# A change to a kernel

A Trainium2 kernel in raw Bass. Each change is traced through the code before it is run; then its result is given, and at the end why.

## The inputs

From the reference program:

~~~python
D_MODEL = 1024
BATCH = 1
SEQ = 512
DEPTH = 2
DEC_BATCH = 8
DEC_SEQ = 4
PAST_LEN = 2048
PAGE_SIZE = 128
N_EVEN = (DEPTH + 1) // 2
N_ODD = DEPTH // 2
WINDOW = 128
ATTN_HEADS = 8
KV_HEADS = 2
HEAD_DIM = 64
ATTN_WIDTH = ATTN_HEADS * HEAD_DIM
KV_WIDTH = KV_HEADS * HEAD_DIM
ROT_DIM = HEAD_DIM // 4
ROPE_THETA = 500000.0
S5_GROUP = 16
S5_WIDTH = D_MODEL // 2
S5_GROUPS = S5_WIDTH // S5_GROUP
S5_STATE = 64
EVEN_IN = ATTN_WIDTH + 2 * KV_WIDTH + S5_WIDTH
EVEN_MIX = ATTN_WIDTH + S5_WIDTH
ML_HEADS = 8
ML_DV = D_MODEL // ML_HEADS
ML_DK = ML_DV // 2
ML_CHUNK = 64
ML_QK = ML_HEADS * ML_DK
ML_WIDTH = ML_HEADS * ML_DV
ODD_IN = 2 * ML_QK + 2 * ML_WIDTH + 2 * ML_HEADS
D_FF = -(-8 * D_MODEL // (3 * 256)) * 256
EPS = 1e-6
kernel_name = 'hybrid_swa_s5_mlstm_step'
~~~

The reference program's inputs, by name, type and shape:

~~~text
x_prompt: float32 [1, 512, 1024]
x_sample: float32 [8, 4, 1024]
cache_k: float32 [1, 8, 128, 2, 64]
cache_v: float32 [1, 8, 128, 2, 64]
state_ssm_re: float32 [1, 8, 32, 64]
state_ssm_im: float32 [1, 8, 32, 64]
state_mlstm_c: float32 [1, 8, 8, 64, 128]
state_mlstm_n: float32 [1, 8, 8, 64]
state_mlstm_m: float32 [1, 8, 8]
norm_mix: float32 [2, 1024]
norm_ffn: float32 [2, 1024]
w_in_even: float32 [1, 1024, 1280]
q_norm: float32 [1, 64]
k_norm: float32 [1, 64]
attn_sinks: float32 [1, 8]
s5_a_re: float32 [1, 32, 64]
s5_a_im: float32 [1, 32, 64]
s5_log_dt: float32 [1, 32, 64]
s5_b_re: float32 [1, 32, 64, 16]
s5_b_im: float32 [1, 32, 64, 16]
s5_c_re: float32 [1, 32, 16, 64]
s5_c_im: float32 [1, 32, 16, 64]
s5_d: float32 [1, 32, 16]
s5_w_glu: float32 [1, 512, 512]
s5_b_glu: float32 [1, 512]
w_out_even: float32 [1, 1024, 1024]
w_in_odd: float32 [1, 1024, 3088]
ml_b_i: float32 [1, 8]
ml_b_f: float32 [1, 8]
ml_out_norm: float32 [1, 1024]
w_out_odd: float32 [1, 1024, 1024]
w_gate: float32 [2, 1024, 2816]
w_up: float32 [2, 1024, 2816]
w_down: float32 [2, 2816, 1024]
~~~

## The kernel

This version passes the check below. Parts that the changes do not touch are left out, as marked.

~~~python
import numpy as np
import concourse.bass as bass
from concourse import mybir
from concourse.alu_op_type import AluOpType as ALU
F32 = mybir.dt.float32
F32R = mybir.dt.float32r
ACT = mybir.ActivationFunctionType
AX = mybir.AxisListType
P = 128
D = 1024
DC = D // P
LP = 512
NB, NT = 8, 4
LS = NB * NT
T = LP + LS
# ... lines 16 to 19 left out
QH, KVH = 8, 2
QG = QH // KVH
NH = QH + KVH
EVEN_IN = 1280
S5G, S5H, S5P = 32, 16, 64
NPAIR = S5G // 2
# ... lines 26 to 37 left out
def constant_tables():
# ... lines 39 to 41 left out
    cols = np.zeros((P, 2 * NH - 2), f)
# ... lines 43 to 50 left out
    swap = np.zeros((P, P), f)
# ... lines 52 to 79 left out
    st = np.arange(LS)
# ... lines 81 to 100 left out
    at, out = 0, {}
# ... lines 102 to 107 left out
        self.eng, self.count, self.open = eng, {}, {}
# ... lines 109 to 113 left out
    def sync(self):
        for name, sem in self.open.items():
            self.eng.wait_ge(sem, self.count[name])
        self.open = {}
class Region:
    def __init__(self, nc, at):
        self.nc, self.at = nc, at
# ... lines 121 to 127 left out
        self.nc, self.I, self.O, self.sems = nc, ins, outs, {}
        self.places, _ = table_places()
        self.ps = nc.alloc_psum_tensor("ps", [P, 8, 512], F32)
# ... lines 131 to 136 left out
        self.sq = r("sq", [P, T])
# ... lines 138 to 149 left out
        self.ident = self.table("ident")
# ... lines 151 to 179 left out
def chunk(t, m, cols=slice(None)):
# ... lines 181 to 191 left out
def load_panels(K, sp, g, dmas, start=0, end=None):
# ... lines 193 to 211 left out
def split_and_take(K, eng, g, split, evac=None, after=None, primed=False, peeled=0):
# ... lines 213 to 226 left out
        if after is not None and s in after.slots:
            split(K, eng, after, s, 0)
def multiply_panels(K, pe, g, ah, al, before_chunk=None, midway=None, unrolled=False, after_panel={}):
# ... lines 230 to 255 left out
def plain_dmas(K, w, kc, m_of=lambda s, i: i * 2 + s):
# ... lines 257 to 263 left out
def square_chunk(K, pool, m, before):
    if not (isinstance(before, int) and before == 0):
        pool.wait_ge(K.sem("summed"), before)
    pool.tensor_tensor(K.sq[:], chunk(K.resid, m), chunk(K.resid, m), ALU.mult).then_inc(K.sem("squared"), 1)
    pool.wait_ge(K.sem("squared"), before + 1)
    pool.tensor_tensor(K.ssum[:], K.ssum[:], K.sq[:], ALU.add).then_inc(K.sem("summed"), 1)
def clear_squares(K, pool, norm):
    if norm > 1:
        pool.wait_ge(K.sem("rms_sum"), norm - 1)
    pool.memset(K.ssum[:], 0.0).then_inc(K.sem("squares_cleared"), 1)
    pool.wait_ge(K.sem("squares_cleared"), norm)
def rms_pe(K, pe, norm):
    pe.wait_ge(K.sem("summed"), DC * norm)
# ... lines 277 to 279 left out
def rms_act(K, act, norm):
    act.wait_ge(K.sem("rms_sum"), norm)
    act.activation(halves(K.rstd[:]), K.ps[:, 6:8, 0:HT], ACT.Ln, scale=1.0 / D, bias=K.eps[:])\
        .then_inc(K.sem("rms_taken"), 1)
    act.wait_ge(K.sem("rms_taken"), norm)
    act.activation(K.rstd[:], K.rstd[:], ACT.Exp, scale=-0.5).then_inc(K.sem("rms_ready"), 1)
def split_x_hi(K, act, norm, chunks=range(DC)):
# ... lines 287 to 289 left out
def split_x_lo(K, dve, norm, chunks=range(DC)):
    for m in chunks:
        dve.wait_ge(K.sem("x_hi"), DC * norm + m + 1)
        dve.scalar_tensor_tensor(K.xl[:, m, :], K.resid[:, m, :], K.gains[:, norm, m:m + 1],
                                 K.xh[:, m, :].bitcast(F32), ALU.mult, ALU.subtract).then_inc(K.sem("x_lo"), 1)
def wait_x(K, pe, norm):
    return lambda k: pe.wait_ge(K.sem("x_lo"), DC * norm + k + 1)
# ... lines 297 to 350 left out
    B = K.ev = Product()
    r = Region(nc, K.scratch_at)
    area = r.at
    B.yh, B.yl = r("ev_yh", [P, DC, T], F32R), r("ev_yl", [P, DC, T], F32R)
    x = Region(nc, area)
    B.xs = Region(nc, area)("ev_xs", [P, 5, D])
    xi_at = x.at
    x_im = x("s5_x_i", [P, NPAIR, NSUB])
    B.X = [Region(nc, 24576 + 128 + T * 4)("s5_x_r", [P, NPAIR, NSUB]), x_im]
    e_at = x.at
    B.E = [x(f"s5_e_{c}", [P, NPAIR, P]) for c in "ri"]
    late = Region(nc, e_at)
    B.R = [late(f"s5_r_{c}", [P, NPAIR, NSUB]) for c in "ri"]
    B.decay = late("s5_decay", [P, NPAIR, NSUB])
    B.tp = late("s5_tp", [P, NPAIR, NSUB])
    B.rot = [x(f"s5_rot_{c}", [P, NPAIR, NSUB]) for c in "ri"]
    t_at = x.at
    B.f_tmp = x("s5_f_tmp", [P, NPAIR // 2, SUB + 1, S5H])
    B.XS = [x(f"s5_xs_{c}", [P, NPAIR, NB]) for c in "ri"]
# ... lines 370 to 372 left out
    B.kt, B.cos_q = late("s5_kt", [P, NPAIR // 4, P]), late("at_cos_q", [P, T])
    B.c_in = [early(f"s5_c_in_{c}", [P, 4, 2, S5P]) for c in "ri"]
    B.par_in = early("s5_par_in", [P, P])
    B.e_tmp = Region(nc, r.at)("s5_e_tmp", [P, NPAIR, SUB, S5H])
    B.proj = r("ev_proj", [P, NH // 2 + 1, T])
    f_at = r.at
    B.F = [r(f"s5_f_{c}", [P, NPAIR, SUB + 1, S5H]) for c in "ri"]
    g_at = r.at
    B.G = r("s5_g", [P, S5G, P])
    B.eb = [B.G[:, 0:NPAIR, :], B.G[:, NPAIR:2 * NPAIR, :]]
    u_at = r.at
    B.U = r("s5_u", [P, S5G, NB + NSUB + NB])
    early = Region(nc, u_at)
    B.b_in = [early(f"s5_b_in_{c}", [P, NPAIR, S5H]) for c in "ri"]
    B.gn = early("ev_gn", [4 * DC, P])
    h_at = r.at
    B.H = [r(f"s5_h_{c}", [P, NPAIR, NB + 1 + NSUB]) for c in "ri"]
    B.ub = Region(nc, h_at)("s5_ub", [P, 4, SUB * NS])
    early = Region(nc, h_at)
    B.junk, B.diag = early("ev_junk", [P, D]), early("ev_diag", [P, T])
    late = Region(nc, h_at)
    B.bbd = [late(f"s5_bbd_{c}", [P, NPAIR, 2 * S5H]) for c in "ri"]
    assert late.at <= r.at
    B.f_tmp2 = late("s5_f_tmp2", [P, NPAIR // 2, SUB + 1, S5H])
    assert late.at <= r.at
    B.pw = [r(f"s5_pw_{c}", [P, NPAIR, SUB + 1]) for c in "ri"]
    B.bb = [r(f"s5_bb_{c}", [P, NPAIR, S5H]) for c in "ri"]
    B.small, B.par = r("s5_small", [P, 18, NPAIR]), r("s5_par", [P, 3 * NPAIR])
    ct_at = r.at
    B.ct = [r(f"s5_ct_{c}", [P, NPAIR, S5H]) for c in "ri"]
    late = Region(nc, ct_at)
    B.h_nat = [late(f"s5_h_nat_{c}", [P, P]) for c in "ri"]
    B.fin_s = [late(f"s5_fin_s_{c}", [P, NB, NPAIR]) for c in "ri"]
    B.npw = r("s5_npw", [P, NPAIR, SUB + 1])
    B.fin_p, B.t8 = r("s5_fin_p", [P, 2, NPAIR]), r("s5_t8", [P, NPAIR, NB])
    B.d_in, B.b_glu = r("s5_d_in", [P, NPAIR // 4]), r("s5_b_glu_t", [P, 4])
    B.stat = r("ev_stat", [P, 5])
    B.g_qk, B.nsink, B.nsink_s = r("at_g_qk", [P, 2]), r("at_nsink", [P, QH]), r("at_nsink_s", [P, KVH])
    assert r.at <= 229368, r.at
    B.rot_tmp = K.ssum[:].rearrange("p t -> p t")[:, 0:LP].rearrange("p (j k) -> p j k", j=NPAIR)
    B.rot_w = K.sq[:, 0:5 * NPAIR].rearrange("p (x j a) -> p x j a", x=5, a=1)
    late = Region(nc, f_at)
    B.wg = late("s5_wg", [P, 4, 512])
    late = Region(nc, f_at + NPAIR * (SUB + 1) * S5H * 4)
    B.o_glu = [late(f"s5_o{x}", [P, T]) for x in range(2)]
    B.sg = [late(f"s5_sg{x}", [P, T]) for x in range(2)]
    assert late.at <= g_at
    B.up = [Region(nc, g_at + m * 4096)(f"s5_up{m}", [P, T]) for m in range(4)]
    y_at = [area + 4 * T * 4, area + 4 * T * 4 + 4096, area + 12 * T * 4, 24576 + 128 + T * 4]
    B.Y = [Region(nc, y_at[m])(f"s5_y{m}", [NS, SUB, P]) for m in range(4)]
    a = Region(nc, K.xh_at)
    B.kc, B.vc = a("at_kc", [P, NB, P]), a("at_vc", [P, NB, P])
    B.sband_in = Region(nc, a.at)("at_sband_in", [P, NB * WIN + LS])
    B.sband = a("at_sband", [P, NB * WIN + LS], F32R)
    B.qs, B.ptn = a("at_qs", [P, QG, LS]), [a(f"at_ptn{x}", [LS, P]) for x in range(2)]
    B.kc_in = Region(nc, a.at)("at_kc_in", [P, NB, P])
    B.pms = [a(f"at_ps{x}", [P, NB * WIN + LS]) for x in range(2)]
    B.pm = [Region(nc, a.at - 4224)("at_p0", [P, QG, 2 * P]), a("at_p1", [P, QG, 2 * P])]
    B.pts = [Region(nc, a.at + 4096 * x)(f"at_pts{x}", [P, NB, P]) for x in range(2)]
    B.pt = [a(f"at_pt{x}", [P, 2, 512]) for x in range(2)]
    assert a.at <= K.panels_at
    tails = [Region(nc, K.panels_at + n * FH * P * 4 + DC * P * 4) for n in range(6)]
    B.k_nat = [tails[0]("at_k_a", [P, 3, P]), tails[1]("at_k_b", [P, 2, P])]
    B.v_nat = [tails[2]("at_v_a", [P, 3, P]), tails[3]("at_v_b", [P, 2, P])]
    B.mx, B.nm = (tails[1]("at_" + n, [P, UN, QG]) for n in ("mx", "nm"))
    B.dk, B.es = (tails[3]("at_" + n, [P, UN, QG]) for n in ("dk", "es"))
    B.sw = [tails[4](f"at_swap_{n}", [P, P]) for n in "kq"]
    B.den, B.inv = tails[4]("at_den", [P, UN, QG]), tails[4]("at_inv", [P, 44])
    B.band_in = Region(nc, tails[5].at)("at_band_in", [P, 2 * P])
    B.band, B.identr = tails[5]("at_band", [P, 2 * P], F32R), tails[5]("at_identr", [P, P], F32R)
    tails = [Region(nc, K.panels_at + n * FH * P * 4 + DC * P * 4) for n in range(6)]
    B.c_sum, B.p_sum = tails[0]("s5_c_sum", [P, NPAIR, S5H]), tails[2]("s5_p_sum", [P, NPAIR, SUB + 1])
    B.b_dif, B.b_sum = (tails[n](f"s5_b_{m}", [P, NPAIR, S5H]) for n, m in ((1, "dif"), (3, "sum")))
    B.sq = Region(nc, 16512 + -(-K.places["head_back"][0] * 4 // 64) * 64)("at_sq", [P, T])
    B.u_d = nc.dram_tensor("u_scratch", [512, SUB * NS], F32, kind="Internal").ap()
    B.k_d = nc.dram_tensor("kernel_scratch", [S5H, S5G * P], F32, kind="Internal").ap()
def phase_even(K, block):
    nc, I, O, sem, ps, B = K.nc, K.I, K.O, K.sem, K.ps, K.ev
    proj, F, G, U, H, X, XS, E, R, rot, decay = B.proj, B.F, B.G, B.U, B.H, B.X, B.XS, B.E, B.R, B.rot, B.decay
    pw, npw, bb, ct, eb, sm = B.pw, B.npw, B.bb, B.ct, B.eb, small_rows(B.small)
    mx, nm, dk, es, den, pm, pt = B.mx, B.nm, B.dk, B.es, B.den, B.pm, B.pt
    g = K.g_even
    cols, swap, cos, sin = (K.table(x) for x in ("head_cols", "rope_swap", "rope_cos", "rope_sin"))
# ... lines 456 to 464 left out
    NORMED = (4, 0, 1, 2, 3)
# ... lines 466 to 494 left out
    def split_lo_of(dve, p):
        s, i = p % 2, p // 2
        dve.wait_ge(K.hi_ready[s], g.n[s] + i + 1)
        dve.tensor_tensor(K.wlo[s][:, 0:DC, :], K.wraw[s][:, 0:DC, :], K.whi[s][:, 0:DC, :].bitcast(F32),
                          ALU.subtract).then_inc(K.lo_ready[s], 1)
    def u_rows(eng, times):
        ud_v = B.u_d.rearrange("(g h) (t x) -> t h g x", h=S5H, t=SUB)
        eng.wait_ge(S["u_out"], 64)
        eng.wait_ge(S["uz"], 2)
        for t in times:
            row, at = SUB - 1 - t, NB if t >= SUB // 2 else 0
            eng.dma_start(U[row * S5H:(row + 1) * S5H, :, at:at + NS], ud_v[t]).then_inc(S["u_in"], 16)
    def kernel_out(eng, tiles):
        eng.wait_ge(S["ktd"], 1)
        for n in tiles:
            eng.dma_start(B.k_d[:, n * 512:(n + 1) * 512], B.kt[n * S5H:(n + 1) * S5H].rearrange("p a x -> p (a x)"))                .then_inc(S["k_out"], 16)
# ... lines 511 to 517 stand in the diff
    @block.sync
    def _(sp):
        dmas = even_panel_dmas(K)
# ... lines 521 to 544 left out
        sp.dma_start(B.band_in[:], K.table_dram("band")).then_inc(S["band"], 16)
        load(2)
        dv = I["s5_d"][0].rearrange("(m a two) h -> m two h a", m=4, two=2)
        for n in range(8):
            sp.dma_start(B.d_in[n * S5H:(n + 1) * S5H, :], dv[n // 2, n % 2], allow_slow_non_contiguous=True).then_inc(S["misc"], 16)
        sp.dma_start(B.b_glu[:], I["s5_b_glu"][0].rearrange("(m p) -> p m", p=P), allow_slow_non_contiguous=True)\
            .then_inc(S["misc"], 16)
        for x, n in enumerate(("q_norm", "k_norm")):
            for two in range(2):
                sp.dma_start(B.g_qk[rows(two), x:x + 1], I[n].rearrange("a d -> d a")).then_inc(S["misc"], 16)
        sp.dma_start(B.nsink[:], I["attn_sinks"][0].partition_broadcast(P)).then_inc(S["misc"], 16)
        sv = I["attn_sinks"].rearrange("a (kv c) -> a c kv", c=QG)
        for c in range(QG):
            sp.dma_start(B.nsink_s[c * LS:(c + 1) * LS, :], sv[0, c].partition_broadcast(LS),
                         allow_slow_non_contiguous=True).then_inc(S["misc"], 16)
        load(3)
        load(4)
        for m in range(4):
            taken(sp, m)
            sp.dma_start(B.u_d[m * P:(m + 1) * P, :], B.ub[:, m, :]).then_inc(S["u_out"], 16)
# ... lines 565 to 608 left out
    def _(pe):
# ... lines 610 to 672 left out
        def inputs_by_row(k):
# ... lines 674 to 682 left out
            ins.then_inc(S["et"], 1)
# ... lines 684 to 690 left out
        def increments(n):
# ... lines 692 to 695 left out
            if n >= 2:
                pe.wait_ge(S["xsb"], 2 * (n - 1))
            for j in range(j0, j1):
                for two in range(2):
                    hp = slice(two * S5P, (two + 1) * S5P)
# ... lines 701 to 703 left out
        def kernel_rows():
# ... lines 705 to 707 left out
            pe.wait_ge(S["xsb"], 12)
            for a in range(4):
                for x in range(2):
                    for m in range(4):
                        j = 4 * m + a
                        ins = pe.matmul(ps[m * LS:(m + 1) * LS, 5, a * P:(a + 1) * P], B.bbd[x][:, j, :],
                                        F[x][:, j, 0:SUB, :].rearrange("p a b -> p (a b)"), start=x == 0, stop=x == 1)
            ins.then_inc(S["ktp"], 1)
# ... lines 716 to 725 stand in the diff
            pe.matmul(ps[:, 7, :], w[:], proj[:, c, 0:LP], start=True, stop=True)
            pe.matmul(ps[:, 4, swapped_sample(n)], w[:], proj[:, c, LP:T], start=True, stop=True).then_inc(S["swap"], 1)
        def key_rows():
            pe.wait_ge(S["rope"], 1)
            pe.wait_ge(S["ms"], 2)
            for i in range(4):
                pe.transpose(ps[:, 7, i * P:(i + 1) * P], proj[:, 4, i * P:(i + 1) * P], K.ident)
            pe.transpose(ps[0:LS, 4, K_T], proj[:, 4, LP:T], K.ident).then_inc(S["kt"], 1)
        def key_columns():
            pe.wait_ge(S["kn"], 3)
            for i in range(4):
                pe.transpose(ps[:, 7, i * P:(i + 1) * P], nat(B.k_nat, i), K.ident)
            pe.transpose(ps[:, 4, K_B], B.k_nat[1][0:LS, 1, :], K.cst[0:LS, 0:LS]).then_inc(S["kb"], 1)
        def value_rows():
            for i in range(4):
                pe.transpose(ps[:, 7, i * P:(i + 1) * P], proj[:, 5, i * P:(i + 1) * P], K.ident)
            pe.transpose(ps[0:LS, 4, V_T], proj[:, 5, LP:T], K.ident).then_inc(S["vt"], 1)
# ... lines 743 to 768 left out
        pe.wait_ge(S["rs"], 2)
# ... lines 770 to 871 left out
        def sample_scores(kv):
            if kv == 0:
                pe.wait_ge(S["parts"], 3)
# ... lines 875 to 887 left out
            pe.matmul(ps[:, banks[2], 0:LS], q, proj[rows(kv), 4, LP:T], start=False, stop=True).then_inc(S["sc"], 1)
        def sample_transposes(kv):
# ... lines 890 to 899 left out
            pe.transpose(ps[0:LS, 2, P:2 * P], B.pms[kv][:, NB * P:], K.ident).then_inc(S["t"], 1)
# ... lines 901 to 914 left out
        pe.wait_ge(S["rope"], 3)
        pe.wait_ge(S["k"], 2)
        pe.wait_ge(S["parts"], 2)
        scores(0)
        pe.wait_ge(S["rs"], 3)
# ... lines 920 to 922 left out
        pe.wait_ge(S["rs"], 4)
        head_sums(4)
        swapped(4)
        pe.wait_ge(S["rs"], 5)
        pe.wait_ge(S["ms"], 3)
        for u in range(8):
# ... lines 929 to 937 left out
            if u == 2:
                pe.wait_ge(S["rope"], 5)
# ... lines 940 to 963 left out
    def _(act):
        act.dma_start(K.ident, I["tables"][:, 0:P]).then_inc(S["const"], 16)
# ... lines 966 to 996 left out
        def square(n):
            rws = P if n < 4 else LS
            act.activation(B.junk[0:rws, :], B.xs[0:rws, n, :], ACT.Square, accum_out=B.stat[0:rws, n:n + 1]).then_inc(S["stat"], 1)
# ... lines 1000 to 1006 left out
        for v, e in tokens:
            act.activation(v, v, ACT.Ln, scale=1.0 / D, bias=e).then_inc(S["sln"], 1)
        act.wait_ge(S["sln"], 2)
        for v, e in tokens:
            act.activation(v, v, ACT.Exp, scale=-0.5).then_inc(S["sinv"], 1)
        act.wait_ge(S["c_t"], 1)
        for x in range(2):
            cp = ps[:, 6 + x, :].rearrange("p (j two h) -> p j two h", two=2, h=S5H)
            for two in range(2):
                hp = slice(two * S5P, (two + 1) * S5P)
# ... lines 1017 to 1023 left out
        def take_inputs(k):
            act.wait_ge(S["et"], k + 1)
# ... lines 1026 to 1032 left out
            take_inputs(k)
        u_rows(act, range(SUB // 2, SUB))
        split_hi_of(act, 7)
# ... lines 1036 to 1044 stand in the diff
            if n == 0:
                act.wait_ge(S["rot"], 1)
            v = ps[:, 5 + n % 2, 0:(j1 - j0) * NS].rearrange("p (j c) -> p j c", c=NS)
            act.copy(X[x][:, j0:j1, :], v[:, :, 0:NSUB]).then_inc(S["xsb"], 1)
            act.copy(XS[x][:, j0:j1, :], v[:, :, NSUB:NS]).then_inc(S["xsb"], 1)
        squared(0)
        take_increments(0)
        act.wait_ge(S["ms"], 2)
        act.wait_ge(S["rc"], 2)
        act.activation(B.inv[:, 0:8], B.inv[:, 0:8], ACT.Sqrt).then_inc(S["inv"], 1)
        act.activation(B.inv[0:LS, 42:44], B.inv[0:LS, 42:44], ACT.Sqrt).then_inc(S["inv"], 1)
# ... lines 1056 to 1081 stand in the diff
        act.wait_ge(S["vt"], 1)
# ... lines 1083 to 1089 stand in the diff
            act.copy(H[x][:, :, 0:NB].rearrange("p j b -> p b j"), ps[:, 6, x * P:(x + 1) * P].rearrange("p (b j) -> p b j", b=NB))\
                .then_inc(S["h0"], 1)
        split_hi_of(act, 10)
        squared(3)
        split_hi_of(act, 11)
        squared(4)
        act.wait_ge(S["rc"], 3)
        act.activation(B.inv[:, 8:42], B.inv[:, 8:42], ACT.Sqrt, scale=1.0 / HD).then_inc(S["inv"], 1)
        def exps(u):
            act.wait_ge(S["nm"], u + 1)
            if u < 8:
# ... lines 1101 to 1104 left out
                for cc in range(2):
                    for kv in range(2):
                        src = ps[:, 2 * ((u + 1) % 2) + kv, :].rearrange("p (c k) -> p c k", c=2)[:, cc, ks]
                        at = 8 + 8 * (2 * hh + cc) + 2 * i + kv
                        ins = act.activation(pm[u % 2][:, 2 * cc + kv, ks], src, ACT.Exp, scale=B.inv[:, at:at + 1],
# ... lines 1110 to 1112 left out
            else:
                kv = u - 8
                act.wait_ge(S["t"], 7 + kv)
                for x, (lo, hi) in enumerate(((0, 512), (512, 1024), (1024, 1056))):
                    ins = act.activation(B.pms[kv][:, lo:hi], ps[:, ((0, 1, 2), (3, 5, 6))[kv][x], 0:hi - lo], ACT.Exp,
                                         scale=B.inv[:, 40 + kv:41 + kv], bias=nm[:, u, 0:1], accum_out=den[:, u, x:x + 1])
# ... lines 1119 to 1141 left out
        def take_outputs(m):
            act.wait_ge(S["ype"], m + 1)
            act.copy(B.Y[m][:].rearrange("p t (a two h) -> p two a t h", two=2, h=S5H)[:, 0],
                     ps[0:NS, 5, :].rearrange("p (a t h) -> p a t h", a=4, h=S5H)).then_inc(S["ya"], 1)
        def sigmoids(m):
# ... lines 1147 to 1151 left out
            act.activation(halves(B.sg[m % 2][:]), ps[:, 5:7, 0:HT], ACT.Tanh, scale=0.5, bias=B.b_glu[:, m:m + 1]).then_inc(S["sig"], 1)
# ... lines 1153 to 1160 left out
        act.copy(B.sband[:], B.sband_in[:]).then_inc(S["parts"], 1)
# ... lines 1162 to 1191 left out
    def _(dve):
# ... lines 1193 to 1270 left out
        def evac(p):
            sl, b = p % 2, acc_bank(p)
            panel_ended(dve, p)
            if p == 0:
                dve.wait_ge(S["rms"], 2)
            if p < 4:
                ub, cut = B.ub[:, p, :].rearrange("p (t x) -> p t x", t=SUB), HT // SUB
                v = lambda t, lo, hi, n: t[:, lo:hi].rearrange("p (c t) -> p c t", t=n)
                for early in range(2):
                    ts, at = (slice(0, 4), NB) if early else (slice(4, 8), 0)
                    for h, (lo, hi) in enumerate(((0, cut), (cut, NSUB))):
                        acc = v(ps[:, b + h, :], 0, (hi - lo) * SUB, SUB)
                        dve.tensor_tensor(ub[:, ts, at + lo:at + hi].rearrange("p t c -> p c t"), acc[:, :, ts],
                                          v(K.rstd, lo * SUB, hi * SUB, SUB)[:, :, ts], ALU.mult)
                    ins = dve.tensor_tensor(ub[:, ts, NSUB * (1 - early):NSUB * (1 - early) + NB].rearrange("p t b -> p b t"),
                                            v(ps[:, b + 1, :], LP - HT, HT, NT), v(K.rstd, LP, T, NT), ALU.mult)
            elif p < EVEN_OUT:
                ins = dve.tensor_tensor(halves(proj[:, EVEN_ORDER[p], :]), ps[:, b:b + 2, 0:HT], halves(K.rstd[:]), ALU.mult)
            else:
                x = halves(K.resid[:, p - EVEN_OUT, :])
                ins = dve.tensor_tensor(x, ps[:, b:b + 2, 0:HT], x, ALU.add)
            ins.then_inc(K.acc_free[sl], 1)
        def panel_end(p):
            evac(p)
            split_lo_of(dve, p + 2)
        sb = S["bb"]
        def b3(name):
            return sm(name).unsqueeze(2).broadcast_to([P, NPAIR, S5H])
# ... lines 1299 to 1305 left out
        split_lo_of(dve, 2)
        se = S["eb"]
        sh = [P, NPAIR, SUB, S5H]
# ... lines 1309 to 1329 stand in the diff
        panel_end(3)
        dve.wait_ge(S["tab"], 32)
        dve.wait_ge(S["misc"], 16 * 18)
        for x in range(2):
            dve.tensor_scalar(B.sw[x][:], swap, B.g_qk[:, 1 - x:2 - x], None, ALU.mult).then_inc(S["swg"], 1)
# ... lines 1335 to 1341 stand in the diff
            dve.wait_ge(S["ms"], k)
            dve.reciprocal(B.inv[rws, cs], B.inv[rws, cs]).then_inc(S["rc"], 1)
        def rotated(n):
# ... lines 1345 to 1351 stand in the diff
        dve.wait_ge(S["ct"], 4)
        dve.wait_ge(S["cosg"], 1)
        f, (ca, cb, cs), (p0, pd, ps_) = output_factors(1)
# ... lines 1355 to 1357 left out
        dve.tensor_tensor(B.f_tmp2[:], cb, ps_, ALU.mult).then_inc(sf, 1)
        panel_end(6)
        dve.wait_ge(sf, 3)
# ... lines 1361 to 1381 stand in the diff
        iv = B.inv[:, 0:8]
        dve.tensor_tensor(heads(B.k_nat[0][:].rearrange("p n x -> p (n x)"), 6), heads(ps[:, 7, 0:3 * P], 6),
                          iv[:, 0:6].unsqueeze(2).broadcast_to([P, 6, HD]), ALU.mult).then_inc(S["kn"], 1)
        dve.tensor_tensor(heads(B.k_nat[1][:, 0, :], 2), heads(ps[:, 7, 3 * P:4 * P], 2), iv[:, 6:8].unsqueeze(2).broadcast_to([P, 2, HD]),
# ... lines 1386 to 1423 stand in the diff
                dve.wait_ge(S["sc"], u + 1)
                m = mx[:, u, :].rearrange("p (c k) -> p c k", c=2)
                for kv in range(2):
                    dve.tensor_reduce(m[:, :, kv], ps[:, 2 * ((u + 1) % 2) + kv, :].rearrange("p (c k) -> p c k", c=2)[:, :, keys(u)],
                                      AX.X, ALU.max).then_inc(S["mx"], 1)
# ... lines 1429 to 1433 left out
            else:
# ... lines 1435 to 1437 left out
                for x in range(3):
                    dve.tensor_reduce(mx[:, u, x:x + 1], ps[:, banks[x], 0:(512, 512, LS)[x]], AX.X, ALU.max).then_inc(S["mx"], 1)
                dve.wait_ge(S["mx"], 24 + 5 * kv + 3)
                dve.tensor_reduce(mx[:, u, 3:4], mx[:, u, 0:3], AX.X, ALU.max).then_inc(S["mx"], 1)
# ... lines 1442 to 1452 left out
        def normed(u):
            n = QG if u < 8 else 1
            dve.wait_ge(S["es"], u + 1)
            if u >= 8:
                dve.tensor_reduce(den[:, u, 3:4], den[:, u, 0:3], AX.X, ALU.add).then_inc(S["den"], 1)
# ... lines 1458 to 1488 left out
        def take_outputs(m):
            dve.wait_ge(S["ype"], m + 1)
            dve.tensor_copy(B.Y[m][:].rearrange("p t (a two h) -> p two a t h", two=2, h=S5H)[:, 1],
                            ps[0:NS, 6, :].rearrange("p (a t h) -> p a t h", a=4, h=S5H)).then_inc(S["yd"], 1)
# ... lines 1493 to 1497 left out
        def finals():
# ... lines 1499 to 1505 left out
            for x in range(2):
                dve.tensor_copy(B.fin_p[:, x, :].unsqueeze(2), H[x][:, :, NB + NSUB:NB + NSUB + 1]).then_inc(S["fin"], 1)
# ... lines 1508 to 1522 left out
        for u in range(8):
# ... lines 1524 to 1539 left out
            if u == 4:
                dve.wait_ge(S["fin_t"], 1)
                dve.tensor_copy(B.t8[0:32].rearrange("p j b -> p (j b)"), ps[0:32, 5, 0:P]).then_inc(S["fin_sb"], 1)
# ... lines 1543 to 1567 left out
    def _(pool):
        st = Steps(pool)
        s = S["scan"]
        sr = sem("e_pool")
# ... lines 1572 to 1575 left out
        st(pool.tensor_copy(w[0], sm("wr").unsqueeze(2)), sr)
        st(pool.tensor_copy(w[1], sm("wi").unsqueeze(2)), sr)
        st.sync()
        for k in range(3):
            cmul(st, pool, sr, *v, *w, *w, tq)
            w, v = v, w
        pool.wait_ge(S["lam"], 2)
        st(pool.memset(pw[0][:, :, 0:1], 1.0), sr)
        st(pool.memset(pw[1][:, :, 0:1], 0.0), sr)
        st(pool.tensor_copy(pw[0][:, :, 1:2], sm("lr").unsqueeze(2)), sr)
        st(pool.tensor_copy(pw[1][:, :, 1:2], sm("li").unsqueeze(2)), sr)
        st.sync()
        for n in (1, 2, 4):
# ... lines 1589 to 1599 stand in the diff
        n = 1
        while n < NSUB - 1:
            k = min(n, NSUB - 1 - n)
            a = [rot[x][:, :, 1:k + 1] for x in range(2)]
            wb = [rot[x][:, :, n:n + 1].broadcast_to([P, NPAIR, k]) for x in range(2)]
# ... lines 1605 to 1615 stand in the diff
        st(pool.tensor_tensor(B.f_tmp[:], cb, ps_, ALU.mult), sr)
        st.sync()
# ... lines 1618 to 1643 stand in the diff
        pool.wait_ge(S["yt"], 4)
        clear_squares(K, pool, 1)
        for c in range(DC):
# ... lines 1647 to 1678 left out
def split_wide_lo(K, dve, norm, m):
    dve.wait_ge(K.sem("x_hi"), DC * norm + m + 1)
# ... lines 1681 to 1700 left out
def phase_ffn(K, block, layer, g_first=None):
# ... lines 1702 to 1710 left out
    norm = 2 * layer + 1
# ... lines 1712 to 1782 left out
    def _(pe):
# ... lines 1784 to 1787 left out
        for half in range(2):
            if half == 0:
                if layer:
                    pe.wait_ge(sem("ml_c_new"), 3)
                multiply_wide(K, pe, g_up[0], K.xx, wait_x(K, pe, norm), rms)
# ... lines 1793 to 1803 left out
    def _(dve):
        def add_resid(g, last):
            half = int(last)
            def evac(s, i):
                take(K, dve, g, s, i)
                m = i * 2 + slots.index(s)
                x = chunk(K.resid, m)
                if wide[half]:
                    dve.wait_ge(low_taken[s], (low_turns[half] + i + 1) * 2)
                    dve.tensor_tensor(low[s][:], low[s][:], x, ALU.add).then_inc(low_added[s], 1)
                    dve.wait_ge(low_added[s], (DC // 2) * (2 * layer + half) + i + 1)
                    dve.tensor_tensor(halves(x), K.acc[s], halves(low[s][:]), ALU.add).then_inc(K.acc_free[s], 1)
                else:
                    dve.tensor_tensor(halves(x), K.acc[s], halves(x), ALU.add).then_inc(K.acc_free[s], 1)
                if last and layer == 0:
                    split_x_lo(K, dve, 2, [m])
                if last and layer and m >= 5:
                    if m == 5:
                        dve.wait_ge(sem("ml_out_c"), 256)
                    for u in range(4 * (m - 5) + 1, 4 * (m - 4), 2):
                        take_unit(dve, dve.tensor_copy, u)
            return evac
        for half in range(2):
            n = turns[half]
            def evac(s, i):
                take(K, dve, g_up[half], s, i)
                turn = low_turns[half] - FH + i + 1
                dve.wait_ge(low_taken[s], turn * 2)
                dve.tensor_tensor(halves(low[s][:]), K.acc[s], halves(low[s][:]), ALU.add).then_inc(K.acc_free[s], 1)
                dve.wait_ge(K.acc_free[s], g_up[half].n[s] + i + 1)
                if s == sg:
                    if half == 0 and isinstance(i, int):
                        dve.wait_ge(sem("rms_ready"), norm)
                    if not (isinstance(i, int) and n + i == 0):
                        dve.wait_ge(gated, n + i)
                    dve.tensor_tensor(gate[:], low[s][:], K.rstd[:], ALU.mult).then_inc(gate_ready, 1)
                else:
                    if not (isinstance(i, int) and n + i == 0):
                        dve.wait_ge(hid_lo, n + i)
                    dve.tensor_tensor(up[:], low[s][:], K.rstd[:], ALU.mult).then_inc(scaled, 1)
                    dve.wait_ge(scaled, n + i + 1)
                    dve.wait_ge(gated, n + i + 1)
                    dve.tensor_tensor(up[:], up[:], act_gate[:], ALU.mult).then_inc(hid, 1)
# ... lines 1847 to 1863 left out
    def _(act):
# ... lines 1865 to 1868 left out
        for half in range(2):
            n = turns[half]
            def evac(s, i):
                take(K, act, g_up[half], s, i)
                take_low(s)
# ... lines 1874 to 2018 left out
def odd_loads(K, sp):
# ... lines 2020 to 2024 left out
    for n, nm in enumerate(("ml_b_i", "ml_b_f")):
        sp.dma_start(B.bias[:, n:n + 1], I[nm][0].unsqueeze(1)).then_inc(s_in, 16)
# ... lines 2027 to 2032 left out
def phase_odd(K, block):
    nc, I, O, sem, ps, B = K.nc, K.I, K.O, K.sem, K.ps, K.ml
    proj, gates, m, rr, wi, ct = B.proj, B.gates, B.m, B.rr, B.wi, B.ct
# ... lines 2036 to 2064 left out
    def split_lo_of(dve, p):
        s, i = p % 2, p // 2
        dve.wait_ge(K.hi_ready[s], n0[s] + i + 1)
        dve.tensor_tensor(K.wlo[s][:, 0:DC, :], K.wraw[s][:, 0:DC, :], K.whi[s][:, 0:DC, :].bitcast(F32),
                          ALU.subtract).then_inc(K.lo_ready[s], 1)
    @block.sync
    def _(sp):
# ... lines 2072 to 2086 left out
        for p in range(2, 31):
            load(p)
            if p == 9:
                sp.wait_ge(S["gates"], 1)
                sp.dma_start(O[8][0, 0].unsqueeze(1), m[:, LP - 1:LP]).then_inc(S["out_c"], 16)
# ... lines 2092 to 2107 left out
    def _(pe):
# ... lines 2109 to 2157 left out
        pe.wait_ge(S["parts"], 1)
# ... lines 2159 to 2167 left out
        def sample_log_weights():
# ... lines 2169 to 2172 left out
            pe.transpose(ps[:, 6, 2 * P:2 * P + LS], B.n0_nat[:], K.ident[0:LS, 0:LS]).then_inc(S["b6"], 1)
# ... lines 2174 to 2188 left out
        def log_weights(h):
# ... lines 2190 to 2194 left out
            else:
                pe.wait_ge(S["parts"], 5)
# ... lines 2197 to 2201 left out
            pe.matmul(ps[:, bank, :].rearrange("p (i t) -> p i t", i=NC), B.identr[:],
                      B.causalr[:].unsqueeze(1).broadcast_to([P, NC, P]), start=False, stop=True).then_inc(S["wpre"], 1)
# ... lines 2204 to 2384 left out
    def _(act):
# ... lines 2386 to 2429 left out
        def squares(h):
# ... lines 2431 to 2507 left out
    def _(dve):
        dve.wait_ge(sem("squares_cleared"), 2)
        s, st = S["gd"], Steps(dve)
        def evac(p):
            sl, i = p % 2, p // 2
            dve.wait_ge(K.panel_done[sl], n0[sl] + i + 1)
            if p == 0:
                dve.wait_ge(sem("rms_ready"), 2)
                dve.tensor_tensor(halves(gates[:, 0, :]), ps[0:MH, 0:2, 0:HT], halves(K.rstd[0:MH, :]), ALU.mult)
                ins = dve.tensor_tensor(halves(gates[:, 1, :]), ps[32:32 + MH, 0:2, 0:HT], halves(K.rstd[32:32 + MH, :]), ALU.mult)
            elif p < W_OUT:
                c = ORDER[p - 1]
                if 4 <= c < 8:
                    ins = dve.scalar_tensor_tensor(halves(proj[:, c, :]), K.acc[sl], DK ** -0.5, halves(K.rstd[:]), ALU.mult, ALU.mult)
                else:
                    ins = dve.tensor_tensor(halves(proj[:, c, :]), K.acc[sl], halves(K.rstd[:]), ALU.mult)
            else:
                x = halves(K.resid[:, p - W_OUT, :])
                ins = dve.tensor_tensor(x, K.acc[sl], x, ALU.add)
            ins.then_inc(K.acc_free[sl], 1)
        def panel_end(p):
            evac(p)
            split_lo_of(dve, p + 2)
# ... lines 2531 to 2781 left out
~~~

## The check

Each version is built for the chip and then run in the instruction-level simulator with its race detector on. The run must end, and the outputs must be finite and agree with the reference within bounds. A version can fail by a data race, a semaphore race, a deadlock, NaN or inf, wrong values, a read of memory that it has not written, or a refusal by the build. The simulator fills memory that was never written with NaN and refuses most reads of bytes that still belong to an earlier tile.

## Change 1, to the kernel above

~~~diff
--- before.py
+++ after.py
@@ -511,7 +511,7 @@
     def kernel_to_g(eng, subs):
         kd_v = B.k_d.rearrange("h (g x) -> h g x", x=P)
         eng.wait_ge(S["k_out"], 128)
-        eng.wait_ge(S["zero"], 1)
+        eng.wait_ge(S["zero"], 2)
         for s in subs:
             row = SUB - 1 - s
             eng.dma_start(G[row * S5H:(row + 1) * S5H, :, s * S5H:P], kd_v[:, :, 0:P - s * S5H]).then_inc(S["g_in"], 16)
@@ -716,10 +716,11 @@
         def head_sums(n):
             c = NORMED[n]
             pe.wait_ge(S["sq"], n + 1)
+            squares = cos if n else B.sq[:]
             for i in range(4):
-                pe.matmul(ps[:, 4, 8 * n + 2 * i:8 * n + 2 * i + 2], B.sq[:, i * P:(i + 1) * P], cols[:, NH - 2:NH], start=True, stop=True)
+                pe.matmul(ps[:, 4, 8 * n + 2 * i:8 * n + 2 * i + 2], squares[:, i * P:(i + 1) * P], cols[:, NH - 2:NH], start=True, stop=True)
             at, col = (0, 42) if n == 0 else (c * LS, 40)
-            pe.matmul(ps[at:at + LS, 4, col:col + 2], B.sq[:, LP:T], cols[:, NH - 2:NH], start=True, stop=True).then_inc(S["ssq"], 1)
+            pe.matmul(ps[at:at + LS, 4, col:col + 2], squares[:, LP:T], cols[:, NH - 2:NH], start=True, stop=True).then_inc(S["ssq"], 1)
         def swapped(n):
             c, w = NORMED[n], B.sw[min(n, 1)]
             taken(pe, EVEN_ORDER.index(c))
@@ -1036,9 +1037,12 @@
         def squared(n):
             c = NORMED[n]
             taken(act, EVEN_ORDER.index(c))
-            if n:
-                act.wait_ge(S["rope"], n)
-            act.activation(B.sq[:], proj[:, c, :], ACT.Square).then_inc(S["sq"], 1)
+            if n == 1:
+                act.wait_ge(S["rope"], 1)
+                act.wait_ge(S["cosg"], 2)
+            elif n:
+                act.wait_ge(S["ssq"], n)
+            act.activation(cos if n else B.sq[:], proj[:, c, :], ACT.Square).then_inc(S["sq"], 1)
         def take_increments(n):
             x, (j0, j1) = n // 3, PORTIONS[n % 3]
             act.wait_ge(S["xpe"], n + 1)
@@ -1056,26 +1060,25 @@
         take_increments(1)
         take_increments(2)
         split_hi_of(act, 8)
+        act.wait_ge(S["band"], 16)
+        act.copy(B.band[:], B.band_in[:]).then_inc(S["parts"], 1)
+        act.copy(B.identr[:], K.ident).then_inc(S["parts"], 1)
         for n in range(3, 6):
             take_increments(n)
-        act.wait_ge(S["f"], 1)
-        act.wait_ge(S["misc"], 16 * 18)
-        act.activation(B.cos_q[:], cos, ACT.Copy, scale=B.g_qk[:, 0:1]).then_inc(S["cosg"], 1)
-        act.wait_ge(S["cosg"], 2)
-        act.activation(cos, cos, ACT.Copy, scale=B.g_qk[:, 1:2]).then_inc(S["cosg"], 1)
         act.wait_ge(S["bz"], 2)
         act.wait_ge(S["eb"], 1)
         for x in range(2):
             for two in range(2):
                 hp = slice(two * S5P, (two + 1) * S5P)
                 act.copy(B.bbd[x][hp, :, two * S5H:(two + 1) * S5H], bb[x][hp]).then_inc(S["hx"], 1)
-        act.wait_ge(S["band"], 16)
-        act.copy(B.band[:], B.band_in[:]).then_inc(S["parts"], 1)
-        act.copy(B.identr[:], K.ident).then_inc(S["parts"], 1)
+        act.wait_ge(S["f"], 1)
+        act.wait_ge(S["misc"], 16 * 18)
+        act.activation(B.cos_q[:], cos, ACT.Copy, scale=B.g_qk[:, 0:1]).then_inc(S["cosg"], 1)
+        squared(1)
         split_hi_of(act, 9)
         act.wait_ge(S["ktp"], 1)
         act.copy(B.kt[:].rearrange("p a x -> p (a x)"), ps[:, 5, :]).then_inc(S["ktc"], 1)
-        squared(1)
+        squared(2)
         act.wait_ge(S["kb"], 1)
         act.copy(proj[:, 4, 0:LP], ps[:, 7, :]).then_inc(S["k"], 1)
         act.copy(proj[:, 4, LP:T], ps[:, 4, K_B]).then_inc(S["k"], 1)
@@ -1083,7 +1086,6 @@
         act.copy(B.v_nat[0][:].rearrange("p n x -> p (n x)"), ps[:, 7, 0:3 * P]).then_inc(S["v"], 1)
         act.copy(B.v_nat[1][:, 0, :], ps[:, 7, 3 * P:4 * P]).then_inc(S["v"], 1)
         act.copy(B.v_nat[1][0:LS, 1, :], ps[0:LS, 4, V_T]).then_inc(S["v"], 1)
-        squared(2)
         act.wait_ge(S["h_t"], 1)
         act.wait_ge(S["ktp"], 1)
         for x in range(2):
@@ -1309,21 +1311,21 @@
         ev = [eb[x].rearrange("p j (s h) -> p j s h", h=S5H) for x in range(2)]
         pb = [ap[:, :, 0:SUB].unsqueeze(3).broadcast_to(sh) for ap in (pw[0], pw[1], B.p_sum)]
         bv = [ap[:].unsqueeze(2).broadcast_to(sh) for ap in (bb[0], B.b_dif, B.b_sum)]
-        dve.wait_ge(S["powers"], 1)
-        dve.tensor_tensor(ev[0], pb[2], bv[0], ALU.mult).then_inc(se, 1)
-        dve.tensor_tensor(ev[1], pb[0], bv[1], ALU.mult).then_inc(se, 1)
         dve.wait_ge(S["sinv"], 2)
         dve.wait_ge(S["const"], 16)
         dve.tensor_tensor(B.diag[:, 0:LP].rearrange("p (n c) -> p n c", n=4), K.ident.unsqueeze(1).broadcast_to([P, 4, P]),
                           B.stat[:, 0:4].unsqueeze(2).broadcast_to([P, 4, P]), ALU.mult).then_inc(S["diag"], 1)
         dve.tensor_scalar(B.diag[0:LS, LP:T], K.ident[0:LS, 0:LS], B.stat[0:LS, 4:5], None, ALU.mult).then_inc(S["diag"], 1)
+        dve.wait_ge(S["powers"], 1)
+        dve.tensor_tensor(ev[0], pb[2], bv[0], ALU.mult).then_inc(se, 1)
+        split_lo_of(dve, 3)
+        dve.tensor_tensor(ev[1], pb[0], bv[1], ALU.mult).then_inc(se, 1)
+        evac(0)
+        evac(1)
         dve.wait_ge(se, 2)
         dve.tensor_tensor(ev[1], ev[1], ev[0], ALU.add).then_inc(se, 1)
-        split_lo_of(dve, 3)
-        evac(0)
-        evac(1)
+        split_lo_of(dve, 4)
         dve.tensor_tensor(B.e_tmp[:], pb[1], bv[2], ALU.mult).then_inc(se, 1)
-        split_lo_of(dve, 4)
         evac(2)
         dve.wait_ge(se, 4)
         dve.tensor_tensor(ev[0], ev[0], B.e_tmp[:], ALU.subtract).then_inc(se, 1)
@@ -1335,7 +1337,11 @@
         dve.tensor_scalar(B.nsink[:], B.nsink[:], -1.0, None, ALU.mult).then_inc(S["ns"], 1)
         dve.tensor_scalar(B.nsink_s[:], B.nsink_s[:], -1.0, None, ALU.mult).then_inc(S["ns"], 1)
         dve.tensor_scalar(B.b_glu[:], B.b_glu[:], 0.5, None, ALU.mult).then_inc(S["ns"], 1)
+        dve.wait_ge(S["et"], 4)
+        dve.memset(G[:, 0:NPAIR, :], 0.0).then_inc(S["zero"], 1)
         panel_end(4)
+        dve.wait_ge(S["et"], 8)
+        dve.memset(G[:, NPAIR:2 * NPAIR, :], 0.0).then_inc(S["zero"], 1)
         panel_end(5)
         def norm(src, rws, cs, k):
             dve.tensor_scalar(B.inv[rws, cs], src, 1.0 / HD, EPS, ALU.mult, ALU.add).then_inc(S["ms"], 1)
@@ -1345,7 +1351,19 @@
             dve.wait_ge(S["swap"], n + 1)
             dve.tensor_tensor(B.sq[:, 0:LP], ps[:, 7, :], sin[:, 0:LP], ALU.mult)
             dve.tensor_tensor(B.sq[:, LP:T], ps[:, 4, swapped_sample(n)], sin[:, LP:T], ALU.mult).then_inc(S["rs"], 1)
+        def rope(n):
+            c = NORMED[n]
+            dve.wait_ge(S["sq"], n + 1)
+            if n:
+                dve.wait_ge(S["cosg"], 2)
+                dve.tensor_tensor(proj[:, c, :], proj[:, c, :], B.cos_q[:], ALU.mult).then_inc(S["qc"], 1)
+            else:
+                dve.scalar_tensor_tensor(proj[:, c, :], proj[:, c, :], B.g_qk[:, 1:2], cos, ALU.mult, ALU.mult).then_inc(S["qc"], 1)
+            dve.wait_ge(S["qc"], n + 1)
+            dve.wait_ge(S["rs"], n + 1)
+            dve.tensor_tensor(proj[:, c, :], proj[:, c, :], B.sq[:], ALU.add).then_inc(S["rope"], 1)
         rotated(0)
+        rope(0)
         norm(ps[:, 4, 0:8], slice(0, P), slice(0, 8), 1)
         norm(ps[0:LS, 4, 42:44], slice(0, LS), slice(42, 44), 2)
         dve.wait_ge(S["u_out"], 64)
@@ -1361,21 +1379,7 @@
         dve.tensor_tensor(f[1], f[1], f[0], ALU.subtract).then_inc(sf, 1)
         dve.wait_ge(sf, 4)
         dve.tensor_tensor(f[0], f[0], B.f_tmp2[:], ALU.subtract).then_inc(sf, 1)
-        id4, idd = B.t8[:, 0:2, :].rearrange("p a b -> p (a b)"), B.t8[:, 2:10, :].rearrange("p (a x) b -> p a (x b)", a=4)
-        dve.tensor_reduce(id4, K.ident.rearrange("p (x h) -> p h x", h=S5H), AX.X, ALU.add).then_inc(S["idd"], 1)
-        dve.wait_ge(S["idd"], 1)
-        dve.tensor_tensor(idd, id4.unsqueeze(1).broadcast_to([P, 4, S5H]), B.d_in[:].unsqueeze(2).broadcast_to([P, 4, S5H]), ALU.mult)\
-            .then_inc(S["idd"], 1)
-        sr, t = S["r"], B.tp[:]
-        dve.wait_ge(S["xsb"], 12)
-        dve.wait_ge(S["rot"], 1)
-        st(dve.tensor_tensor(R[0][:], X[0][:], rot[0][:], ALU.mult), sr)
-        st(dve.tensor_tensor(t, X[1][:], rot[1][:], ALU.mult), sr)
-        st(dve.tensor_tensor(R[1][:], X[1][:], rot[0][:], ALU.mult), sr)
-        st.sync()
-        st(dve.tensor_tensor(R[0][:], R[0][:], t, ALU.add), sr)
-        st.sync()
-        panel_end(7)
+        evac(7)
         dve.wait_ge(S["kt"], 1)
         dve.wait_ge(S["inv"], 2)
         heads = lambda ap, n: ap.rearrange("p (n d) -> p n d", d=HD)
@@ -1386,38 +1390,58 @@
                           ALU.mult).then_inc(S["kn"], 1)
         dve.tensor_tensor(heads(B.k_nat[1][0:LS, 1, :], 2), heads(ps[0:LS, 4, K_T], 2),
                           B.inv[0:LS, 42:44].unsqueeze(2).broadcast_to([LS, 2, HD]), ALU.mult).then_inc(S["kn"], 1)
+        sr, t = S["r"], B.tp[:]
+        dve.wait_ge(S["xsb"], 12)
+        dve.wait_ge(S["rot"], 1)
+        st(dve.tensor_tensor(R[0][:], X[0][:], rot[0][:], ALU.mult), sr)
+        st(dve.tensor_tensor(t, X[1][:], rot[1][:], ALU.mult), sr)
+        st(dve.tensor_tensor(R[1][:], X[1][:], rot[0][:], ALU.mult), sr)
+        split_lo_of(dve, 9)
         rotated(1)
+        rope(1)
+        st.sync()
+        st(dve.tensor_tensor(R[0][:], R[0][:], t, ALU.add), sr)
+        st.sync()
+        st(dve.tensor_tensor(t, X[0][:], rot[1][:], ALU.mult), sr)
+        id4, idd = B.t8[:, 0:2, :].rearrange("p a b -> p (a b)"), B.t8[:, 2:10, :].rearrange("p (a x) b -> p a (x b)", a=4)
+        dve.tensor_reduce(id4, K.ident.rearrange("p (x h) -> p h x", h=S5H), AX.X, ALU.add).then_inc(S["idd"], 1)
+        dve.wait_ge(S["idd"], 1)
+        dve.tensor_tensor(idd, id4.unsqueeze(1).broadcast_to([P, 4, S5H]), B.d_in[:].unsqueeze(2).broadcast_to([P, 4, S5H]), ALU.mult)\
+            .then_inc(S["idd"], 1)
+        dve.wait_ge(S["idd"], 2)
         dve.wait_ge(S["ktc"], 1)
         dve.tensor_tensor(B.kt[:, :, 0:S5H], B.kt[:, :, 0:S5H], idd, ALU.add).then_inc(S["ktd"], 1)
-        st(dve.tensor_tensor(t, X[0][:], rot[1][:], ALU.mult), sr)
         st.sync()
         st(dve.tensor_tensor(R[1][:], R[1][:], t, ALU.subtract), sr)
         st.sync()
         fl = lambda ap: ap.rearrange("p j c -> p (j c)")
         dve.wait_ge(S["dec"], 2)
+        rotated(2)
+        rope(2)
+        evac(8)
         for x in range(2):
             st(dve.tensor_tensor_scan(fl(X[x][:]), fl(decay[:]), fl(R[x][:]), 0.0, ALU.mult, ALU.add), sr)
         st.sync()
-        rotated(2)
-        evac(8)
+        evac(9)
         h = [H[x][:, :, NB + 1:NB + 1 + NSUB] for x in range(2)]
         st(dve.tensor_tensor(R[0][:], X[0][:], rot[0][:], ALU.mult), sr)
+        rotated(3)
+        rope(3)
         st(dve.tensor_tensor(t, X[1][:], rot[1][:], ALU.mult), sr)
         st(dve.tensor_tensor(R[1][:], X[1][:], rot[0][:], ALU.mult), sr)
         st.sync()
         dve.wait_ge(S["ktp"], 1)
         dve.tensor_tensor(h[0], R[0][:], t, ALU.subtract).then_inc(S["h"], 1)
-        evac(9)
+        rotated(4)
+        rope(4)
+        dve.wait_ge(S["h"], 1)
+        st(dve.tensor_tensor(t, X[0][:], rot[1][:], ALU.mult), sr)
         st(dve.memset(H[0][:, :, NB:NB + 1], 0.0), S["hz"])
         st(dve.memset(H[1][:, :, NB:NB + 1], 0.0), S["hz"])
-        rotated(3)
-        dve.wait_ge(S["h"], 1)
-        st(dve.tensor_tensor(t, X[0][:], rot[1][:], ALU.mult), sr)
+        dve.wait_ge(S["ssq"], 5)
+        norm(ps[:, 4, 8:42], slice(0, P), slice(8, 42), 3)
         st.sync()
         dve.tensor_tensor(h[1], R[1][:], t, ALU.add).then_inc(S["h"], 1)
-        rotated(4)
-        dve.wait_ge(S["ssq"], 5)
-        norm(ps[:, 4, 8:42], slice(0, P), slice(8, 42), 3)
         def maxima(u):
             if u < 8:
                 i, hh = units[u]
@@ -1589,11 +1613,11 @@
             a = [pw[x][:, :, 1:n + 1] for x in range(2)]
             wb = [pw[x][:, :, n:n + 1].broadcast_to([P, NPAIR, n]) for x in range(2)]
             cmul(st, pool, sr, pw[0][:, :, n + 1:2 * n + 1], pw[1][:, :, n + 1:2 * n + 1], *a, *wb, B.rot_tmp[:, :, 0:n])
-        st(pool.tensor_tensor(B.p_sum[:], pw[0][:], pw[1][:], ALU.add), sr)
+        pool.tensor_tensor(B.p_sum[:], pw[0][:], pw[1][:], ALU.add).then_inc(S["powers"], 1)
         st(pool.tensor_tensor(npw[:], pw[0][:], pw[1][:], ALU.subtract), sr)
         st.sync()
         st(pool.memset(rot[0][:, :, 0:1], 1.0), sr)
-        pool.memset(rot[1][:, :, 0:1], 0.0).then_inc(S["powers"], 1)
+        st(pool.memset(rot[1][:, :, 0:1], 0.0), sr)
         st(pool.tensor_copy(rot[0][:, :, 1:2], w[0]), sr)
         st(pool.tensor_copy(rot[1][:, :, 1:2], w[1]), sr)
         st.sync()
@@ -1605,11 +1629,15 @@
             cmul(st, pool, sr, rot[0][:, :, n + 1:n + 1 + k], rot[1][:, :, n + 1:n + 1 + k], *a, *wb, B.rot_tmp[:, :, 0:k])
             n += k
         pool.memset(K.sq[:, 0:1], 0.0).then_inc(S["rot"], 1)
+        pool.wait_ge(S["u_out"], 64)
+        for x in range(2):
+            pool.memset(B.bbd[x][:], 0.0).then_inc(S["bz"], 1)
         pool.wait_ge(S["ct"], 4)
         pool.tensor_tensor(B.c_sum[:], ct[0][:], ct[1][:], ALU.add).then_inc(S["cosg"], 1)
         pool.wait_ge(S["eb"], 5)
         pool.wait_ge(S["cosg"], 1)
         st.open = {}
+        pool.wait_ge(S["powers"], 1)
         f, (ca, cb, cs), (p0, pd, ps_) = output_factors(0)
         st(pool.tensor_tensor(f[0], cs, p0, ALU.mult), sr)
         st(pool.tensor_tensor(f[1], ca, pd, ALU.mult), sr)
@@ -1618,26 +1646,9 @@
         st(pool.tensor_tensor(f[1], f[1], f[0], ALU.subtract), sr)
         st.sync()
         pool.tensor_tensor(f[0], f[0], B.f_tmp[:], ALU.subtract).then_inc(S["f"], 1)
-        pool.wait_ge(S["u_out"], 64)
-        for x in range(2):
-            pool.memset(B.bbd[x][:], 0.0).then_inc(S["bz"], 1)
-        def rotate(n):
-            c = NORMED[n]
-            pool.wait_ge(S["swap"], n + 1)
-            if n < 2:
-                pool.wait_ge(S["cosg"], 3 - n)
-            pool.tensor_tensor(proj[:, c, :], proj[:, c, :], B.cos_q[:] if n else cos, ALU.mult).then_inc(S["qc"], 1)
-            pool.wait_ge(S["qc"], n + 1)
-            pool.wait_ge(S["rs"], n + 1)
-            pool.tensor_tensor(proj[:, c, :], proj[:, c, :], B.sq[:], ALU.add).then_inc(S["rope"], 1)
-        rotate(0)
-        pool.wait_ge(S["e"], 8)
-        pool.memset(G[:], 0.0).then_inc(S["zero"], 1)
         pool.wait_ge(S["xpe"], 6)
         pool.memset(decay[:, :, 0:1], 0.0).then_inc(S["dec"], 1)
         pool.tensor_copy(decay[:, :, 1:NSUB], sm("m8").unsqueeze(2).broadcast_to([P, NPAIR, NSUB - 1])).then_inc(S["dec"], 1)
-        for n in range(1, 5):
-            rotate(n)
         pool.wait_ge(S["rope"], 5)
         pool.tensor_copy(B.qs[:], proj[:, 0:QG, LP:T]).then_inc(S["qs"], 1)
         pool.wait_ge(S["fin"], 4)
~~~

### Trace

1. Hunks in the diff's order.
   - `kernel_to_g`: `zero` wait 1 to 2.
   - `head_sums(n)`: reads table `cos` instead of `B.sq` for n ≥ 1 (bank 4, `ssq`).
   - `squared(n)`: writes `cos` for n ≥ 1; waits on `rope`, `cosg`, `ssq`.
   - ACT order: band and `identr` copies earlier, `bbd` copies before the `f` wait, in-place `cos` scaling gone, `squared(1)` and `squared(2)` earlier.
   - DVE: `diag` before the `ev` products; `split_lo_of` 3 and 4 moved.
   - DVE: `G` cleared in halves on `et` 4 and 8.
   - DVE: new `rope(n)` replaces the Pool's `rotate(n)`; `idd`, the R products, `split_lo_of(9)`, `evac(9)` and `norm` move.
   - Pool: `powers` raised by `p_sum`; `bbd` clear earlier; `G` clear and rotations removed.

2. `zero`. Two increments, both by DVE: `G[:, 0:NPAIR, :]` and `G[:, NPAIR:2 * NPAIR, :]`. The halves are disjoint and together cover all 32 groups. `kernel_to_g` waits 2, so the DMA follows both clears. The halves are `eb[0]` and `eb[1]`, which PE reads in `inputs_by_row(k)`. `et` 8 covers eight calls. `et` 4 covers `eb[0]` if calls 0–3 take x=0; lines 674–682 are left out. With 16 pairs of 128 columns, one part is four 512-column banks, so four calls per part fits.

3. Can the `et` waits block PE? Before the `et` 4 wait DVE has run `panel_end(3)`, giving low parts through 5. Before the `et` 8 wait `panel_end(4)` has given part 6 and freed slot 0. ACT prints `take_inputs(k)` before `split_hi_of(act, 7)`, so the takes there do not need panel 7. No cycle shows; PE's exact order is unprinted.

4. `cos` as scratch. Its old values are read by ACT's `cos_q` and by `rope(0)`. `squared(1)` waits `rope` 1 (`rope(0)` finished) and `cosg` 2. Pool's `c_sum` gives `cosg` 1; ACT's `cos_q` gives 2. Can `cos_q` count first? It follows `wait_ge(S["f"], 1)`, and Pool raises `f` after `c_sum` and its own `cosg` 1 wait. So DVE's `cosg` 1 wait has a single meaning too. The in-place key gain is replaced by `scalar_tensor_tensor(proj, g_qk[:, 1:2], cos, mult, mult)`: the same product, with `g_qk` already covered by DVE's `misc` wait of 288.

5. Reuse of `cos` for n = 2, 3, 4. `squared(n)` waits `ssq` n. For n=2, `ssq` 2 means `head_sums(0)` and `(1)` have finished reading. `head_sums(2)` waits `sq` 3. The middle and last trips (3 with 3, 4 with 4) match. The shape is [P, 544], as the `proj` multiply needed already.

6. `rope(n)`. It waits `sq` n+1 before overwriting `proj`, so ACT has read it; the preceding `rotated(n)` waits `swap` n+1, so PE has read it. The `qc` n+1 wait covers the in-place product and `rs` n+1 covers `B.sq`. The Trainium skill's page on VectorE says its drain does not make a same-engine read-after-write safe; these waits supply what it asks for. `rs` is attached only to the second `rotated` write, but the first precedes it on the strict FIFO engine, and `rotated` itself is unchanged.

7. Does `rotated(n+1)` overwrite `B.sq` while `rope(n)` reads it? Before, the ACT chain through `rope` n separated them; now for n+1 ≥ 2 `squared` no longer waits on `rope`. Both accesses are now DVE instructions in program order, the read first and the write second. For n+1=3, PE's `rope` 3 wait before `scores(0)` also separates them. For 2 and 4 a DVE wait stands between: the `st.sync()` after the `R[0]` add for 2, and the one after the two products that follow `rope(3)` for 4. Each of these waits is for a DVE instruction issued after the read, so the read has finished before the write.

8. DVE moves. In the `se` chain counts run 1 `ev[0]`, 2 `ev[1]`, 3 the add, 4 `e_tmp`; waits 2 and 4 still fit. `split_lo_of(3)` needs panel 1, which does not wait for `diag`. The `t` products keep `st.sync()` around each reuse, and `wait_ge(S["h"], 1)` still precedes the final `t`. `idd` gains `wait_ge(S["idd"], 2)` before its use.

9. `split_lo_of(9)` now follows the `kt` and `xsb` 12 waits. If PE ran panel 9 before `key_rows`, this would block. Those PE lines are left out. ACT's `split_hi_of(act, 9)` needs only `rope` 1, `cosg` 2, `misc` and earlier takes, all reachable. `evac(8)` and `evac(9)` stay between `rotated(2)` and `rotated(3)`, so `scores(0)` and `swapped(3)` keep their supply.

10. ACT's `squared(2)` now stands before the `kb` wait and needs `ssq` 2, that is `head_sums(1)`. If PE ran `value_rows` (needing ACT's `k`) before `head_sums(1)`, the two would wait on each other. Lines 743–768, which set that order, are left out. The old ACT order ran `squared(1)` before the `kb` wait, which lets `head_sums(1)` precede `key_columns`; nothing printed proves it.

11. Bank 4. `swapped(1)` writes banks 7 and 4; the guard against ACT's `v` copies, PE's wait for `v` 3, stands ahead of `head_sums(2)`. ACT's `ms` 2 and `rc` 2 waits remain ahead of `squared(1)`.

12. Pool. `p_sum` raises `powers` outside `st`; Pool waits `powers` 1 before reading it in `output_factors(0)`. DVE's use of `npw` follows `cosg` 1, after Pool's `st.sync()`. The `rot[1]` memset joins `st` and is synced. The `bbd` clear keeps its `u_out` 64 wait; `ub` spans 9216 bytes against `bbd`'s 4096, so the old contents are finished. `u_out` needs evacs 0–3, which do not need `f`. `decay` keeps `xpe` 6.

13. Band copies keep the `band` 16 wait, and their place, `tails[5]`, holds no other printed buffer. The `bbd` copies keep `bz` 2 and `eb` 1.

14. No printed line yields a certain fault. The riskiest new access is `squared(n)` writing `cos`, closed by `act.wait_ge(S["ssq"], n)` and, for n=1, `rope` 1 with `cosg` 2. The remaining risk is a wait cycle through PE's unprinted order (steps 9, 10). A pass is expected, with deadlock the next possibility.

Verdict before the run: it passes the check (chance of passing: 66 in 100).

### Result

The version failed with a data race.

~~~text
RaceCondition: Single-core race (core 0)
WRITE(at_k_a_154) without proper synchronization with prior op READ(s5_c_sum_169) which is Pool instruction #94, but this WRITE is only synchronized with Pool instructions through #93.
Prior Instruction I-3273 :  PL TensorTensor wait:S[e_powers]>=1 out=[dt.float32@s5_f_r_89_set:[[2304, 128], [1, 1152]]] in=[dt.float32@s5_c_sum_169_set:[[256, 128], [16, 8], [0, 9], [1, 16]], dt.float32@s5_pw_r_104_set:[[144, 128], [1, 72], [0, 16]]] op=AluOpType.mult  update:S[e_pool]++1
Current Instruction I-2705 : DVE TensorTensor wait:S[e_inv]>=2 out=[dt.float32@at_k_a_154_set:[[384, 128], [1, 384]]] in=[dt.float32@ps_set+3584:[[4096, 128], [1, 384]], dt.float32@at_inv_165_set:[[44, 128], [1, 6], [0, 64]]] op=AluOpType.mult  update:S[e_kn]++1
~~~

## Trying a fix

The message sets DVE's write of `at_k_a` (`B.k_nat[0]`, waiting on `inv` 2) against Pool's read of `s5_c_sum` in `f[0] = cs * p0`, instruction #94; DVE is ordered only through Pool's #93. Both tiles start at `tails[0]`. Formerly Pool ran `rotate(0)` after its output factors; its `rope` 1 let PE run `key_rows`, whose `kt` DVE awaited. Replacing it by DVE's `rope(0)` cut that path, since `cosg` 1 covers only the production of `c_sum`. A repair can order Pool's factors before the first `k_nat` write. Pool raises `f` after them, so DVE can wait for it there; an earlier wait would only hold back `rope(0)`. The twin overlay, `p_sum` under `v_nat[0]`, is safe from Pool's factors: ACT already waits for `f`.

~~~diff
--- before.py
+++ after.py
@@ -1382,4 +1382,5 @@
         evac(7)
         dve.wait_ge(S["kt"], 1)
+        dve.wait_ge(S["f"], 1)
         dve.wait_ge(S["inv"], 2)
         heads = lambda ap, n: ap.rearrange("p (n d) -> p n d", d=HD)
~~~

Pool raises `f` after the product that reads `c_sum`, so the `k_nat` write then follows that read. No printed input of Pool's factors (`u_out` 64, `ct` 4, `eb` 5) depends on later DVE work, so the wait should close no cycle. No count or space changes. A second lost order from Pool's former rotations, or a cycle through PE's left-out lines around `ssq` 2 or panel 9, may still show. Chance of passing: 70 in 100.

The patched version passed the check.

The pass confirms that ordering the `k_nat` write behind Pool's factors closes the race; the patched version was not run on a chip. The patch cures the fault and keeps the change, but `f` covers the whole factor chain, so DVE's key scaling also waits for factor steps after the product that reads `c_sum`, the one step that the message names. "An earlier wait would only hold back `rope(0)`" is false: a wait just before `evac(7)`, after `rope(0)`, would give the same order without holding `rope(0)` back; that place was not run.

## Why change 1 failed

The deciding rule comes from the code and the message: a write into reused bytes must be ordered after every read of their earlier contents, by a chain of waits where another engine reads them; the wait for the data being written need not give that order. Before the change Pool's program order gave that cover, because the same engine finished its factors before it raised the increment that started the key path.

On a chip, the Trainium skill's architecture page says engines run independently and unsynchronised access is a real hazard. A late Pool could read key data as c_sum and corrupt F. Whether timing brings that about is not run.

The trace in hindsight. No step visited the DVE write to `B.k_nat[0]`. Step 1 summed up the Pool hunk with "`G` clear and rotations removed", and step 12 then checked `powers`, `bbd` and `decay`. Neither asked what `rope` 1, raised from Pool after `f`, had ordered for others.

Step 6 checked the new `rope(n)` only for `proj` and `B.sq`, and did not follow `rope` 1 on into `key_rows`.

Step 13 looked at `tails[5]` alone and called it free of other printed buffers, although `B.band_in` starts at the same place as `B.band`. Step 9 was wrong that `split_hi_of(act, 9)` needs only `rope` 1, `cosg` 2, `misc` and earlier takes: ACT's waits for `band` 16, `bz` 2, `eb` 1 and `f` 1 stand ahead of it too. The deadlock worry of steps 9 and 10 did not come about: the patched version, with the same order there, passed. What came instead was a race, so step 14 was wrong to leave a wait cycle as the only remaining risk, and the access it named as riskiest, `squared(n)` writing `cos`, was not where the fault lay.

To carry over. When a semaphore's increment moves to another engine or to another place in a program, list what had finished before it was raised at the old place. Then check that every later access that relied on this, such as a write that reuses those bytes under another name, is still ordered by some path.
